# A change to a kernel

A Trainium2 kernel in raw Bass. Each change is traced through the code before it is run; then its result is given, and at the end why.

## The inputs

From the reference program:

~~~python
D_MODEL = 1024
BATCH = 1
SEQ = 512
DEPTH = 2
CHUNK = 64
EPS = 1e-6
ROPE_THETA = 10000.0
MASK_VALUE = -1e30
A_HEADS = 8
A_KV_HEADS = 2
A_HEAD_DIM = 64
A_WIDTH = A_HEADS * A_HEAD_DIM
A_KV_WIDTH = A_KV_HEADS * A_HEAD_DIM
WINDOW = 128
WINDOW_CHUNKS = WINDOW // CHUNK
B_GROUPS = 8
B_GROUP_DIM = 64
B_WIDTH = B_GROUPS * B_GROUP_DIM
B_BLOCK = 128
C_HEADS = 4
C_KEY_DIM = 128
C_VAL_DIM = 128
C_WIDTH = C_HEADS * C_KEY_DIM
N_BRANCH = 3
BRANCH_WIDTH = 512
IN_SIZES = (A_WIDTH, A_KV_WIDTH, A_KV_WIDTH, A_WIDTH,
            B_WIDTH, B_WIDTH, B_WIDTH,
            C_WIDTH, C_WIDTH, C_WIDTH, C_WIDTH,
            N_BRANCH * D_MODEL)
IN_WIDTH = sum(IN_SIZES)
SPLIT_IDX = tuple(int(i) for i in np.cumsum(IN_SIZES)[:-1])
kernel_name = "hybrid_swa_gmlp_hgrn2_block"
_drawn_inputs = setup_inputs
def setup_inputs(seed: int = 0) -> dict:
    key = jax.random.key(seed)
    ks = jax.random.split(key, 16)
    f32 = jnp.float32
    x = jax.random.normal(ks[0], (BATCH, SEQ, D_MODEL), f32)
    offsets = jax.random.randint(ks[1], (BATCH, 1), 0, 1024, dtype=jnp.int32)
    positions = (offsets + jnp.arange(SEQ, dtype=jnp.int32)[None, :]).astype(jnp.int32)
    w_in = jax.random.normal(ks[2], (DEPTH, D_MODEL, IN_WIDTH), f32) * D_MODEL ** -0.5
    b_merge = jax.random.normal(ks[3], (DEPTH, N_BRANCH, D_MODEL), f32) * 0.1
    w_branch = jax.random.normal(ks[4], (DEPTH, N_BRANCH, BRANCH_WIDTH, D_MODEL), f32) * BRANCH_WIDTH ** -0.5
    w_out = jax.random.normal(ks[5], (DEPTH, D_MODEL, D_MODEL), f32) * (0.5 * D_MODEL ** -0.5)
    norm_g = 1.0 + 0.05 * jax.random.normal(ks[6], (DEPTH, D_MODEL), f32)
    final_g = 1.0 + 0.05 * jax.random.normal(ks[7], (D_MODEL,), f32)
    attn_sinks = 0.5 * jax.random.normal(ks[8], (DEPTH, A_HEADS), f32)
    sp_w = jax.random.normal(ks[9], (DEPTH, B_GROUPS, B_BLOCK, B_BLOCK), f32) * (0.5 * B_BLOCK ** -0.5)
    sp_b = 1.0 + 0.1 * jax.random.normal(ks[10], (DEPTH, B_GROUPS, B_BLOCK), f32)
    sp_ln_g = 1.0 + 0.05 * jax.random.normal(ks[11], (DEPTH, B_WIDTH), f32)
    sp_ln_b = 0.05 * jax.random.normal(ks[12], (DEPTH, B_WIDTH), f32)
    hgrn_lb = jax.random.normal(ks[13], (DEPTH, C_WIDTH), f32)
    hgrn_norm_g = 1.0 + 0.05 * jax.random.normal(ks[14], (DEPTH, C_WIDTH), f32)
    return {"x": x, "positions": positions, "w_in": w_in, "b_merge": b_merge,
            "w_branch": w_branch, "w_out": w_out, "norm_g": norm_g, "final_g": final_g,
            "attn_sinks": attn_sinks, "sp_w": sp_w, "sp_b": sp_b, "sp_ln_g": sp_ln_g,
            "sp_ln_b": sp_ln_b, "hgrn_lb": hgrn_lb, "hgrn_norm_g": hgrn_norm_g}
def setup_inputs(seed=0):
    import zlib
    import numpy as np
    out = dict(_drawn_inputs(seed))
    spreads = {}
    factors = {'b_merge': 5.188,
     'attn_sinks': 62.35,
     'sp_b': 3.819,
     'sp_ln_g': 21.896,
     'sp_ln_b': 22.33,
     'hgrn_norm_g': 5.009}
    for name, (base, spread) in spreads.items():
        noise = np.random.default_rng([zlib.crc32(name.encode()), seed]).standard_normal(out[name].shape)
        drawn = base * np.exp(spread * noise) if base else spread * noise
        out[name] = __import__('jax').numpy.asarray(drawn.astype(out[name].dtype))
    for name, factor in factors.items():
        out[name] = (out[name] * factor).astype(out[name].dtype)
    return out
~~~

## The kernel

This version passes the check below. Parts that the changes do not touch are left out, as marked.

~~~python
from contextlib import ExitStack
import numpy as np
import concourse.bass as bass
from concourse import mybir
DEPTH, T, D = 2, 512, 1024
P = 128
KT = D // P
TB = T // P
A_HEADS, HD = 8, 64
EPS = 1e-6
ROPE_THETA = 10000.0
MASK_VALUE = -1e30
AQ, AK, AV, AG, BU, BV, BG, CQ, CF, CI, CG, MG = (
    int(v) for v in np.cumsum([0, 512, 128, 128, 512, 512, 512, 512, 512, 512, 512, 512]))
UC = 256
KB = 1024
UNITS = ([("q", 0), ("q", 1), ("k", 0), ("v", 0)]
         + [(k, p) for p in range(2) for k in ("cf", "cq", "ci")]
         + [("bv", 0), ("bv", 1), ("ag", 0), ("ag", 1), ("bu", 0), ("bu", 1)]
         + [("bg", 0), ("bg", 1), ("cg", 0), ("cg", 1)]
         + [(k, p * 3 + n) for p in range(4) for n in range(3) for k in ("merge", "mix")]
         + [("out", o) for o in range(4)])
NU = len(UNITS)
JOBS = [(u, t) for u in range(NU) for t in range(1 if UNITS[u][0] in ("k", "v") else 2)]
NJ = len(JOBS)
KIND = [UNITS[u][0] for u, _ in JOBS]
FIRST = {UNITS[u]: n for n, (u, t) in enumerate(JOBS) if t == 0}
JOBS_TO = [max(n for n, (v, _) in enumerate(JOBS) if v == u) + 1 for u in range(NU)]
BY_VECTOR = ("cf", "cq", "ag", "bu", "bg", "cg", "merge", "mix", "out")
EVAC_NO = []
# ... lines 31 to 33 left out
SG_JOBS = [n for n in range(NJ) if KIND[n] in ("ag", "bu", "bg", "cg")]
GATE_JOBS = [n for n in SG_JOBS if KIND[n] != "bu"]
BRANCH = {"ag": 0, "bg": 1, "cg": 2}
LEVELS = 7
DIAG = (12, 25)
LATE = {0: 2, 1: 2, 3: 4, 4: 5}
ROPE_AT = (2, 3, 3, 4, 5)
E_POOL, E_VEC, E_OUT = (3, 7), (0, 1, 2, 4, 5, 6), (0, 1, 2, 3, 4, 5, 7, 6)
NJP = 3
WB, RB = 2, 3
assert NU % WB == 0 and NU % RB == 0
def constants():
# ... lines 46 to 56 left out
    c[:, o] = np.tile(freq, P // (HD // 2))
    c[:, o + 1] = np.where(np.arange(P) % HD < HD // 2, -2.0, 2.0)
    return c
def build(nc, x, positions, w_in, b_merge, w_branch, w_out, norm_g, final_g, attn_sinks, sp_w, sp_b,
          sp_ln_g, sp_ln_b, hgrn_lb, hgrn_norm_g, consts, out):
    f32, f32r, i32 = mybir.dt.float32, mybir.dt.float32r, mybir.dt.int32
    ALU = mybir.AluOpType
    ACT = mybir.ActivationFunctionType
    AX = mybir.AxisListType.X
    SCALE = HD ** -0.5
    NC_ = consts.shape[1]
    ctx = ExitStack()
    with ctx:
        base = [-(-nc.sbuf_base // 32) * 32]
        def region(kib):
            at = base[0]
            base[0] += int(kib * KB)
            return at
        def at(name, shape, offset, dt=f32):
            return nc.alloc_sbuf_tensor_at(name, shape, dt, offset=offset)
        XT = at("xT", [P, KT, T], region(16))
        HH = at("h_hi", [P, KT, T], r_hh := region(16), f32r)
        HL = at("h_lo", [P, KT, T], region(16), f32r)
        r_raw = region(8 * RB)
        RAW = at("w_raw", [P, RB, KT * UC], r_raw)
        WLO = at("w_lo", [P, RB, KT * UC], r_raw, f32r)
        WHI = at("w_hi", [P, WB, KT * UC], region(8 * WB), f32r)
        r_brh, r_brl = region(24), region(24)
        BRH = at("branch_hi", [P, 3, 4, T], r_brh, f32r)
        BRL = at("branch_lo", [P, 3, 4, T], r_brl, f32r)
        OX = at("branch_out", [P, 3, 4, T], r_brh)
        r_ob, r_oc3 = r_brh + 8 * KB, r_brh + 22 * KB
        SPW = at("sp_w_rows", [P, 8, P], r_ob)
        LNG = at("ln_g", [P, T], r_ob + 4 * KB)
        LNB = at("ln_b", [P, T], r_ob + 6 * KB)
        SPB = at("sp_b_rows", [P, 4, P], r_oc3)
        PR = at("probs", [P, 2, TB, P], r_brl)
        VF = at("v_a_features", [P, T], r_brl)
        VA = at("v_a", [P, TB, P], r_brl + 4 * KB)
        KP = at("k_rot", [P, T], r_brl + 6 * KB)
        BC = [at(f"decay_cum{p}", [P, 2, T], r_brl + (8 + 8 * p) * KB) for p in range(2)]
        KK = [at(f"key_c{p}", [P, 2, T], r_brl + (12 + 8 * p) * KB) for p in range(2)]
        r_scr = region(40)
        YH = at("y_hi", [P, KT, T], r_scr, f32r)
        YL = at("y_lo", [P, KT, T], r_scr + 16 * KB, f32r)
        GM = at("merge_gate", [P, 2, 2, T], r_scr + 32 * KB)
        XTOK = at("x_tokens", [P, TB, D], r_scr)
        QP = at("q_rot", [P, 4, T], r_scr)
        GV = at("gelu_v", [P, TB, T], r_scr)
        PT = at("probsT", [P, 2, T], r_scr + 8 * KB)
        WT = at("sp_wT", [P, 8, P], r_scr + 8 * KB)
        QC = [at(f"query_c{p}", [P, 2, T], r_scr + (12 + 4 * p) * KB) for p in range(2)]
        VC = at("v_c", [P, TB, T], r_scr + 20 * KB)
        XL = [at(f"level_ops{b}", [P, 2 * T], r_scr + (28 + 4 * b) * KB) for b in range(2)]
        KHT = at("k_hatT", [P, 2, 3, P], r_scr + 36 * KB)
        VB = at("v_a_even", [P, TB, P], r_scr + 36 * KB)
        E = [at(f"decay{b}", [P, 2 * T], region(4)) for b in range(2)]
        SS = at("sum_sq", [P, T], base[0] - 2 * KB)
        QS = at("q_halves_swapped", [P, 3, T], base[0] - 8 * KB)
        r_at = region(4)
        AT = at("attnT", [P, 2, T], r_at)
        R1 = at("rope_cos", [P, T], r_at)
        R2 = at("rope_sin", [P, T], r_at + 2 * KB)
        TP = at("product", [P, 2, T], r_at)
        ST = at("state", [P, 2, 3, P], region(3))
        r_sg = region(4)
        SG = at("gate", [P, 2, T], r_sg)
        QR = at("q_raw", [P, 3, T], r_sg)
        TT = at("full", [P, 2, T], region(4))
        CST = at("consts", [P, NC_], region(NC_ * 4 / KB))
        ONE = at("ones", [P, P], region(0.5))
        RS = at("rstd", [P, T], region(2))
        COS = at("cos", [P, T], region(2))
        SIN = at("sin", [P, T], region(2))
        base[0] = -(-base[0] // 32) * 32
        small = at("small", [P, 250], region(1000 / KB))
        assert DEPTH == 2
        assert base[0] <= nc.sbuf_usable_end, (base[0], nc.sbuf_usable_end)
        VL = small[:, 0:96].rearrange("p (l c) -> p l c", l=2)
        VC48 = small[:, 96:144]
        SK, NSK = small[:, 152:160], small[:, 160:168]
        MX = small[:, 168:172]
        NM = small[:, 172:180].rearrange("p (b t) -> p b t", b=2)
        SM = small[:, 180:188].rearrange("p (b t) -> p b t", b=2)
        ES = small[:, 188:196].rearrange("p (b t) -> p b t", b=2)
        DN = small[:, 196:200]
        RD = small[:, 200:204]
        BS = small[:, 204:228].rearrange("p (b s) -> p b s", b=4)
        MV = small[:, 228:236].rearrange("p (b s) -> p b s", b=4)
        RL = small[:, 236:240]
        EP = small[:, 240:241]
        PIH = small[:, 241:242]
        RT = small[:, 242:246]
        VR = at("vec_rows", [96, P], r_brl)
        LBT = at("lb_work", [P, 64], r_brl + 1 * KB)
        POSI = at("pos_int", [P, T], r_brh, i32)
        ANG = at("angle", [P, T], r_brh + 2 * KB)
        TRN = at("turns", [P, T], r_brh + 4 * KB)
        SH = at("sin_half", [P, T], r_brh + 6 * KB)
        CH = at("cos_half", [P, T], r_brh + 8 * KB)
        OUT = at("out_tokens", [P, TB, D], r_hh)
        FGB = at("final_g_rows", [P, D], r_hh + 16 * KB)
        ID = CST[:, 0:P]
        FREQ, SIGN2 = (CST[:, P + 16 * LEVELS + c:P + 16 * LEVELS + c + 1] for c in (0, 1))
        def mask(lev):
            return CST[:, P + 16 * lev:P + 16 * (lev + 1)].bitcast(mybir.dt.uint8)
        ng = VC48[:, 0:8]
        bm = VC48[:, 8:32]
        hng, lb, oml, noml = (VC48[:, c:c + 4] for c in (32, 36, 40, 44))
        PJ = [ctx.enter_context(nc.psum_tensor(f"pj{b}", [P, T], f32)) for b in range(NJP)]
        M = [ctx.enter_context(nc.psum_tensor(f"mx{b}", [P, T], f32)) for b in range(5)]
        def sem(name):
            return ctx.enter_context(nc.semaphore(name))
        layer_sems = []
        def lsem(name):
            layer_sems.append(sem(name))
            return layer_sems[-1]
        layer_done = lsem("layer_done")
        raw_in = [lsem(f"raw_in{b}") for b in range(RB)]
        side_in = lsem("side_in")
        w_hi, w_lo, w_lo_vec = lsem("w_hi"), lsem("w_lo"), lsem("w_lo_vec")
        pj_done = lsem("pj_done")
        act_evac, vec_evac = lsem("act_evac"), lsem("vec_evac")
        norm_sum, rstd_ready = lsem("norm_sum"), lsem("rstd_ready")
        vT_done, va_ready = lsem("vT_done"), lsem("va_ready")
        clamped, vb_ready, sg_ready, gm_ready = (
            lsem(n) for n in ("clamped", "vb_ready", "sg_ready", "gm_ready"))
        vec_step, act_step, pool_step = lsem("vec_step"), lsem("act_step"), lsem("pool_step")
        vecs_ready = lsem("vecs_ready")
        rope_done = lsem("rope_done")
        scores_done, negmax_ready, exp_done = lsem("scores_done"), lsem("negmax_ready"), lsem("exp_done")
        probs_ready, pT_done, pT_evac, pv_done = lsem("probs_ready"), lsem("pT_done"), lsem("pT_evac"), lsem("pv_done")
        oa_evac, first_zero = lsem("oa_evac"), lsem("first_zero")
        sig_ready, logf_ready = lsem("sig_ready"), lsem("logf_ready")
        c_keys = lsem("c_keys")
        diff_done, decay_ready, ops_ready = lsem("diff_done"), lsem("decay_ready"), lsem("ops_ready")
        lev_done, at_evac = lsem("lev_done"), lsem("at_evac")
        khat_ready, khT_done, khT_evac = lsem("khat_ready"), lsem("khT_done"), lsem("khT_evac")
        upd_done, state_ready, oc_done = lsem("upd_done"), lsem("state_ready"), lsem("oc_done")
        oc_evac, ocn_done, oc_rstd, oc_ready = lsem("oc_evac"), lsem("ocn_done"), lsem("oc_rstd"), lsem("oc_ready")
        wT_done, wT_evac, wT_ready = lsem("wT_done"), lsem("wT_evac"), lsem("wT_ready")
        ln_stats, ln_rstd, ln_scaled, gv_ready = lsem("ln_stats"), lsem("ln_rstd"), lsem("ln_scaled"), lsem("gv_ready")
        sv_done = lsem("sv_done")
        gated, br_hi, br_lo = lsem("gated"), lsem("br_hi"), lsem("br_lo")
        y_full, y_hi, y_lo = lsem("y_full"), lsem("y_hi"), lsem("y_lo")
        sq_ready, ss_added = lsem("sq_ready"), lsem("ss_added")
        first_num, last_num = layer_sems[0].num, layer_sems[-1].num
        assert last_num - first_num + 1 == len(layer_sems)
        layer_go, layer_seen = sem("layer_go"), sem("layer_seen")
        first_in = [sem(f"first_in{u}") for u in range(RB)]
        xg_hi, xg_lo = sem("xg_hi"), sem("xg_lo")
        first_hi, first_lo, first_lo_vec = sem("first_hi"), sem("first_lo"), sem("first_lo_vec")
        ss_ready = sem("ss_ready")
        x_in = [sem(f"x_in{j}") for j in range(KT // 2)]
        vec_in, cst_in, pos_in = sem("vec_in"), sem("cst_in"), sem("pos_in")
        fill_done, xT_done, xT_evac = sem("fill_done"), sem("xT_done"), sem("xT_evac")
        pro_step = sem("pro_step")
        p_half = sem("p_half")
        p_vec, p_act, p_sq, p_ss = sem("p_vec"), sem("p_act"), sem("p_sq"), sem("p_ss")
        vecT_done, p_diff, p_exp, p_trig, p_sin = sem("vecT_done"), sem("p_diff"), sem("p_exp"), sem("p_trig"), sem("p_sin")
        fg_in = sem("fg_in")
        e_sum, e_rstd, e_tr, e_scaled = (sem(n) for n in ("e_sum", "e_rstd", "e_tr", "e_scaled"))
        e_evac, e_evac_pool, out_sent = sem("e_evac"), sem("e_evac_pool"), sem("out_sent")
        def out_bank(n):
            return (M[0:4] + PJ + M[4:])[n]
        def bank_of(n):
            return M[n] if n < 2 else PJ[n % NJP]
        def evacuated(eng, n):
            which, value = EVAC_NO[n]
            eng.wait_ge(act_evac if which == "a" else vec_evac, value)
        def unit_loads(layer, u):
            kind, i = UNITS[u]
            def w(col, n):
                return w_in[layer, :, col:col + n].rearrange("(k p) c -> p k c", p=P)
            buf = RAW[:, u % RB, :].rearrange("p (k c) -> p k c", c=UC)
            if kind in ("q", "ag"):
                c0 = (AQ if kind == "q" else AG) + 2 * HD * i
                tiles = buf.rearrange("p k (j g d) -> p k g j d", j=2, g=2)
                return [(tiles[:, :, g, j, :], w(c0 + 4 * HD * g + HD * j, HD)) for g in range(2) for j in range(2)]
            if kind == "mix":
                p, n = divmod(i, 3)
                rows = w_branch[layer, n, :, p * UC:(p + 1) * UC]
                if n == 0:
                    r = rows.rearrange("(g j d) c -> g d j c", g=2, j=4)
                    return [(buf[g * HD:(g + 1) * HD, 0:4, :], r[g]) for g in range(2)]
                return [(buf[:, 0:4, :], rows.rearrange("(k p) c -> p k c", p=P))]
            if kind == "out":
                return [(buf, w_out[layer, :, i * UC:(i + 1) * UC].rearrange("(k p) c -> p k c", p=P))]
            if kind in ("k", "v"):
                return [(buf[:, :, 0:P], w(AK if kind == "k" else AV, P))]
            if kind == "merge":
                p, n = divmod(i, 3)
                return [(buf, w(MG + n * D + p * UC, UC))]
            c0 = {"cf": CF, "cq": CQ, "ci": CI, "bv": BV, "bu": BU, "bg": BG, "cg": CG}[kind]
            return [(buf, w(c0 + i * UC, UC))]
        def part(buf, u, half):
            kind = UNITS[u][0]
            kn, cn = (4 if kind == "mix" else KT), (P if kind in ("k", "v") else UC)
            return buf.rearrange("p (k c) -> p k c", c=UC)[:, half * kn // 2:(half + 1) * kn // 2, 0:cn]
        LOADS = [4 if kind in ("q", "ag") else 2 if kind == "mix" and i % 3 == 0 else 1 for kind, i in UNITS]
        def loaded(u):
            return 16 * sum(LOADS[v] for v in range(RB, u + 1) if v % RB == u % RB)
        def load_weights(eng, layer, u):
            for dst, src in unit_loads(layer, u):
                eng.dma_start(dst, src).then_inc(first_in[u], 16)
        def x_bank(k):
            return (M[2:] + PJ)[k % 6]
        block = ctx.enter_context(nc.Block())
        @block.sync
        def _(sp):
            sp.dma_start(CST[:, :], consts[:, :]).then_inc(cst_in, 16)
            for j in range(KT // 2):
                c = slice(2 * j * P, 2 * (j + 1) * P)
                sp.dma_start(XTOK[:, :, c], x[0, :, c].rearrange("(b p) d -> p b d", p=P)).then_inc(x_in[j], 16)
                if j == 1:
                    load_weights(sp, 0, 0)
            for u in range(1, RB):
                load_weights(sp, 0, u)
            sp.wait_ge(p_trig, 1)
            with sp.Fori(0, DEPTH) as layer:
                sp.wait_ge(layer_go, layer + 1)
                sp.sem_inc(layer_seen, 1)
                sp.dma_start(SPW[:, :, :], sp_w[layer].rearrange("g t s -> t g s")).then_inc(side_in, 16)
                sp.dma_start(LNG[:, :], sp_ln_g[layer].partition_broadcast(P)).then_inc(side_in, 16)
                sp.dma_start(LNB[:, :], sp_ln_b[layer].partition_broadcast(P)).then_inc(side_in, 16)
                for g in range(2):
                    sp.dma_start(SPB[g * HD:(g + 1) * HD, :, :],
                                 sp_b[layer].rearrange("(c g) t -> g c t", g=2)[g].partition_broadcast(HD))\
                      .then_inc(side_in, 16)
                sp.dma_start(SK, attn_sinks[layer].partition_broadcast(P)).then_inc(side_in, 16)
                for u in range(RB, NU):
                    sp.wait_ge(pj_done, JOBS_TO[u - RB])
                    for dst, src in unit_loads(layer, u):
                        sp.dma_start(dst, src).then_inc(raw_in[u % RB], 16)
                for u in range(RB):
                    sp.wait_ge(pj_done, JOBS_TO[NU - RB + u])
                    load_weights(sp, DEPTH - 1, u)
                sp.drain().then_inc(layer_done, 1)
            sp.wait_ge(xg_lo, (DEPTH + 1) * KT)
            sp.dma_start(FGB[:, :], final_g.partition_broadcast(P)).then_inc(fg_in, 16)
            for n in E_OUT:
                half, tb = divmod(n, TB)
                c = slice(half * T, (half + 1) * T)
                if n in E_POOL:
                    sp.wait_ge(e_evac_pool, E_POOL.index(n) + 1)
                else:
                    sp.wait_ge(e_evac, E_VEC.index(n) + 1)
                sp.dma_start(out[0, tb * P:(tb + 1) * P, c], OUT[:, tb, c]).then_inc(out_sent, 16)
            sp.wait_ge(out_sent, 16 * 2 * TB)
        @block.tensor
        def _(pe):
            pe.wait_ge(cst_in, 16)
            for k in range(KT):
                if k % 2 == 0:
                    pe.wait_ge(x_in[k // 2], 16)
                if k >= 6:
                    pe.wait_ge(xT_evac, k - 5)
                for tb in range(TB):
                    last = pe.transpose(x_bank(k)[:, tb * P:(tb + 1) * P], XTOK[:, tb, k * P:(k + 1) * P], ID)
                last.then_inc(xT_done, 1)
                if k == 1:
                    pe.wait_ge(vec_in, 16 * 4)
                    pe.transpose(M[0][:, 0:80], VR[0:80, :], CST[0:80, 0:80]).then_inc(vecT_done, 1)
            pe.wait_ge(fill_done, 1)
            def operands(n):
                u, t = JOBS[n]
                kind, i = UNITS[u]
                wh = WHI[:, u % WB, :].rearrange("p (k c) -> p k c", c=UC)
                wl = WLO[:, u % RB, :].rearrange("p (k c) -> p k c", c=UC)
                if kind == "mix":
                    return bank_of(n), wh, wl, BRH[:, i % 3], BRL[:, i % 3], 4
                if kind == "out":
                    return bank_of(n), wh, wl, YH, YL, KT
                return bank_of(n), wh, wl, HH, HL, KT
            def claim(n, layer):
                u, t = JOBS[n]
                if t == 0 and u < 2:
                    if u == 1:
                        pe.wait_ge(first_lo, 2 * layer + 2)
                    pe.wait_ge(first_lo_vec, 2 * layer + u + 1)
                elif t == 0:
                    pe.wait_ge(w_lo, u - 1)
                    pe.wait_ge(w_lo_vec, u - 1)
                if n >= NJP + 2:
                    evacuated(pe, n - NJP)
            def three(bank, wh, wl, ah, al, first, final):
                pe.matmul(bank, wh, ah, start=first, stop=False)
                pe.matmul(bank, wh, al, start=False, stop=False)
                return pe.matmul(bank, wl, ah, start=False, stop=final)
            def project_both(n, layer):
                claim(n, layer)
                claim(n + 1, layer)
                for k in range(KT):
                    if n == 0:
                        pe.wait_ge(xg_lo, layer * KT + k + 1)
                        if k == KT // 2:
                            pe.wait_ge(first_lo, 2 * layer + 1)
                        if k == KT - 1:
                            pe.wait_ge(layer_go, layer + 1)
                    else:
                        pe.wait_ge(y_lo, k + 1)
                    for t in range(2):
                        bank, wh, wl, ah, al, kn = operands(n + t)
                        c = slice(t * P, (t + 1) * P)
                        last = three(bank[:, :], wh[:, k, c], wl[:, k, c], ah[:, k, :], al[:, k, :],
                                     k == 0, k == KT - 1)
                        if k == KT - 1:
                            last.then_inc(pj_done, 1)
            def project(n, layer):
                claim(n, layer)
                u, t = JOBS[n]
                kind, i = UNITS[u]
                bank, wh, wl, ah, al, kn = operands(n)
                if kind in ("ci", "bv"):
                    for b in range(2):
                        tok = slice((2 * t + b) * P, (2 * t + b + 1) * P)
                        for k in range(KT):
                            last = three(bank[:, b * UC:(b + 1) * UC], ah[:, k, tok], al[:, k, tok],
                                         wh[:, k, :], wl[:, k, :], k == 0, k == KT - 1)
                    last.then_inc(pj_done, 1)
                    return
                if kind == "mix" and i < 3 and t == 0:
                    pe.wait_ge(br_lo, 4 * (i + 1))
                c = slice(t * P, (t + 1) * P)
                for k in range(kn):
                    last = three(bank[:, :], wh[:, k, c], wl[:, k, c], ah[:, k, :], al[:, k, :],
                                 k == 0, k == kn - 1)
                last.then_inc(pj_done, 1)
            def transpose_values():
                evacuated(pe, FIRST[("v", 0)])
                for tb in range(TB):
                    last = pe.transpose(M[2][:, tb * P:(tb + 1) * P], VF[:, tb * P:(tb + 1) * P], ID)
                last.then_inc(vT_done, 1)
            def scores(i):
                j, g = divmod(i, 2)
                if i == 0:
                    pe.wait_ge(rope_done, 5)
                else:
                    pe.wait_ge(exp_done, i)
                d = slice(g * HD, (g + 1) * HD)
                for tb in range(TB):
                    q0 = tb * P
                    pe.matmul(M[0][64:128, q0:q0 + P], QP[d, j, q0 + 64:q0 + P], KP[d, q0:q0 + P],
                              start=True, stop=True)
                    last = pe.matmul(M[0][0:64, q0:q0 + 64], QP[d, j, q0:q0 + 64], KP[d, q0:q0 + 64],
                                     start=True, stop=True)
                    if tb > 0:
                        last = pe.matmul(M[0][0:64, q0 + 64:q0 + P], QP[d, j, q0:q0 + 64], KP[d, q0 - 64:q0],
                                         start=True, stop=True)
                last.then_inc(scores_done, 1)
            def transpose_probs(i):
                pe.wait_ge(probs_ready, i + 1)
                if i >= 1:
                    pe.wait_ge(pT_evac, i)
                for tb in range(TB):
                    last = pe.transpose(M[1][:, tb * P:(tb + 1) * P], PR[:, i % 2, tb, :], ID)
                last.then_inc(pT_done, 1)
# ... lines 414 to 428 left out
            def diagonal(p):
                evacuated(pe, FIRST[("cq", p)] + 1)
                pe.wait_ge(c_keys, p + 1)
                if p == 1:
                    pe.wait_ge(oc_rstd, 1)
                for hh in range(2):
                    for tb in range(TB):
                        b = slice(tb * P, (tb + 1) * P)
                        last = pe.matmul(M[3 + hh][:, b], KK[p][:, hh, b], QC[p][:, hh, b], start=True, stop=True)
                last.then_inc(lev_done, 1)
# ... lines 439 to 450 left out
            def transpose_khat(p):
                pe.wait_ge(khat_ready, p + 1)
                pe.wait_ge(at_evac, (LEVELS + 1) * (p + 1))
                for hh in range(2):
                    for c in range(3):
                        last = pe.transpose(M[3 + hh][:, c * P:(c + 1) * P], KK[p][:, hh, c * P:(c + 1) * P], ID)
                last.then_inc(khT_done, 1)
            def state_updates(p):
                pe.wait_ge(khT_evac, p + 1)
                evacuated(pe, FIRST[("ci", p)] + 1)
                for hh in range(2):
                    h = 2 * p + hh
                    for c in range(3):
                        last = pe.matmul(M[3 + hh][:, c * P:(c + 1) * P], KHT[:, hh, c, :],
                                         VC[:, c, h * P:(h + 1) * P], start=True, stop=True)
                last.then_inc(upd_done, 1)
# ... lines 467 to 478 left out
            def head_norm(p):
                pe.wait_ge(oc_evac, p + 1)
                for hh in range(2):
                    last = pe.matmul(M[3 + hh][:, :], ONE[:, :], AT[:, hh, :], start=True, stop=True)
                last.then_inc(ocn_done, 1)
            def transpose_spatial():
                pe.wait_ge(side_in, 16 * 6)
                pe.wait_ge(pT_evac, A_HEADS)
                for g in range(8):
                    last = pe.transpose(M[g // 4][:, (g % 4) * P:(g % 4 + 1) * P], SPW[:, g, :], ID)
                last.then_inc(wT_done, 1)
# ... lines 490 to 556 left out
            def chained(ins):
                steps[0] += 1
                ins.then_inc(act_step, 1)
                act.wait_ge(act_step, steps[0])
# ... lines 561 to 565 left out
            def scaled_hi(k, layer):
                return act.activation(HH[:, k, :], XT[:, k, :], ACT.Copy, scale=VL[:, layer, k:k + 1])
            def split_first(u, value):
                act.wait_ge(first_in[u], value)
                for half in range(2):
                    act.activation(part(WHI[:, u, :], u, half), part(RAW[:, u, :], u, half), ACT.Copy)\
                       .then_inc(first_hi, 1)
# ... lines 573 to 587 left out
            def rsqrt(dst, src, scale):
                chained(act.activation(dst, src, ACT.Ln, bias=EP, scale=scale))
                return act.activation(dst, dst, ACT.Exp, scale=-0.5)
            def split_hi(u, layer):
                if u < RB:
                    act.wait_ge(first_in[u], 16 * LOADS[u] * (layer + 1))
                else:
                    act.wait_ge(raw_in[u % RB], loaded(u))
                if u >= WB:
                    act.wait_ge(pj_done, JOBS_TO[u - WB])
                for half in range(2):
                    act.activation(part(WHI[:, u % WB, :], u, half), part(RAW[:, u % RB, :], u, half), ACT.Copy)\
                       .then_inc(w_hi, 1)
# ... lines 601 to 627 left out
            def values():
                act.wait_ge(vT_done, 1)
                for b in range(TB):
                    last = act.activation(VA[:, b, :], M[2][:, b * P:(b + 1) * P], ACT.Copy, scale=RT[:, b:b + 1])
                last.then_inc(va_ready, 1)
            def gate(n):
                s = SG_JOBS.index(n)
                evacuated(act, n)
                fn = ACT.Gelu_apprx_tanh if KIND[n] == "bu" else ACT.Silu
                act.activation(SG[:, s % 2, :], SG[:, s % 2, :], fn).then_inc(sg_ready, 1)
            def merge_gate(n):
                u, t = JOBS[n]
                i = UNITS[u][1]
                p, b = divmod(i, 3)
                c = 8 * b + 2 * p + t
                evacuated(act, n)
                act.activation(GM[:, i % 2, t, :], GM[:, i % 2, t, :], ACT.Sigmoid, bias=bm[:, c:c + 1])\
                   .then_inc(gm_ready, 1)
# ... lines 646 to 657 left out
            def probsT_out(i):
                act.wait_ge(pT_done, i + 1)
                if i >= 2:
                    act.wait_ge(pv_done, i - 1)
                act.activation(PT[:, i % 2, :], M[1][:, :], ACT.Copy).then_inc(pT_evac, 1)
            def forget(p):
                act.wait_ge(clamped, p + 1)
                act.activation(KK[p][:, :, :], BC[p][:, :, :], ACT.Sigmoid).then_inc(sig_ready, 1)
                act.wait_ge(sig_ready, p + 1)
                for hh in range(2):
                    h = 2 * p + hh
                    last = act.activation(BC[p][:, hh, :], KK[p][:, hh, :], ACT.Ln,
                                          bias=lb[:, h:h + 1], scale=oml[:, h:h + 1])
                last.then_inc(logf_ready, 1)
            def decay_exp(p, lev):
                act.wait_ge(diff_done, (LEVELS + 1) * p + lev + 1)
                act.activation(E[lev % 2][:, :], E[lev % 2][:, :], ACT.Exp).then_inc(decay_ready, 1)
            def block_exp(p):
                act.wait_ge(diff_done, (LEVELS + 1) * (p + 1))
                act.wait_ge(ops_ready, LEVELS * (p + 1))
                act.activation(E[1][:, 0:6 * P], E[1][:, 0:6 * P], ACT.Exp)
                act.activation(E[0][:, :], BC[p][:, :, :].rearrange("p h t -> p (h t)"), ACT.Exp)\
                   .then_inc(decay_ready, 1)
            def khatT_out(p):
                act.wait_ge(khT_done, p + 1)
                if p == 1:
                    act.wait_ge(upd_done, 1)
                for hh in range(2):
                    last = act.activation(KHT[:, hh, :, :], M[3 + hh][:, 0:3 * P].rearrange("p (c d) -> p c d", c=3),
                                          ACT.Copy)
                last.then_inc(khT_evac, 1)
            def recurrent_evac(p):
                act.wait_ge(oc_done, p + 1)
                for hh in range(2):
                    act.activation(OX[:, 2, 2 * p + hh, :], M[3 + hh][:, :], ACT.Copy)
                    last = act.activation(AT[:, hh, :], M[3 + hh][:, :], ACT.Square)
                last.then_inc(oc_evac, 1)
            def head_rstd(p):
                act.wait_ge(ocn_done, p + 1)
                for hh in range(2):
                    last = act.activation(AT[:, hh, :], M[3 + hh][:, :], ACT.Ln, bias=EP, scale=1.0 / P)
                chained(last)
                act.activation(AT[:, :, :], AT[:, :, :], ACT.Exp, scale=-0.5).then_inc(oc_rstd, 1)
            def spatialT_out():
                act.wait_ge(wT_done, 1)
                act.wait_ge(pv_done, A_HEADS)
                for b in range(2):
                    last = act.activation(WT[:, 4 * b:4 * b + 4, :],
                                          M[b][:, :].rearrange("p (g t) -> p g t", g=4), ACT.Copy)
                last.then_inc(wT_evac, 1)
            def ln_rsqrt():
                act.wait_ge(ln_stats, 1)
                rsqrt(RL, MV[:, :, 1], 1.0).then_inc(ln_rstd, 1)
            def branch_hi(n):
                gi = GATE_JOBS.index(n)
                act.wait_ge(gated, SG_JOBS.index(n) + 1)
                kind = KIND[n]
                ct = n - FIRST[(kind, 0)]
                act.activation(BRH[:, BRANCH[kind], ct, :], TT[:, gi % 2, :], ACT.Copy).then_inc(br_hi, 1)
            def y_high(m):
                act.wait_ge(y_full, m + 1)
                act.activation(YH[:, m, :], TT[:, m % 2, :], ACT.Copy).then_inc(y_hi, 1)
            def next_x(m):
                evacuated(act, FIRST[("out", 0)] + m)
                if m >= 2:
                    act.wait_ge(ss_added, m - 1)
                act.activation(TP[:, m % 2, :], XT[:, m, :], ACT.Square).then_inc(sq_ready, 1)
                scaled_hi(m, DEPTH - 1).then_inc(xg_hi, 1)
            def token_rstd():
                act.wait_ge(norm_sum, 1)
                act.activation(RT, M[3][:, 0:TB], ACT.Ln, bias=EP, scale=1.0 / D)
                chained(act.activation(RS[:, :], M[4][:, :], ACT.Ln, bias=EP, scale=1.0 / D))
                act.activation(RT, RT, ACT.Exp, scale=-0.5)
                act.activation(RS[:, :], RS[:, :], ACT.Exp, scale=-0.5).then_inc(rstd_ready, 1)
                act.wait_ge(rstd_ready, 1)
# ... lines 733 to 779 left out
            for n in E_POOL:
                half, tb = divmod(n, TB)
                act.wait_ge(e_rstd, 1)
                act.wait_ge(e_tr, n + 1)
                act.activation(OUT[:, tb, half * T:(half + 1) * T], out_bank(n)[:, :], ACT.Copy,
                               scale=RT[:, tb:tb + 1]).then_inc(e_scaled, 1)
        @block.gpsimd
        def _(pool):
            pool.memset(ONE[:, :], 1.0)
            pool.memset(EP, EPS)
            pool.memset(PIH, float(np.pi / 2)).then_inc(fill_done, 1)
            pool.sem_inc(layer_go, 1)
            def sub(dst, full, hi):
                return pool.tensor_tensor(out=dst, in0=full, in1=hi.bitcast(f32), op=ALU.subtract)
            def split_lo(u):
                pool.wait_ge(w_hi, 2 * (u - 1) - 1)
                sub(part(WLO[:, u % RB, :], u, 0), part(RAW[:, u % RB, :], u, 0), part(WHI[:, u % WB, :], u, 0))\
                    .then_inc(w_lo, 1)
            def split_first(u, value):
                pool.wait_ge(first_hi, value)
                sub(part(WLO[:, u, :], u, 1), part(RAW[:, u, :], u, 1), part(WHI[:, u, :], u, 1))\
                    .then_inc(first_lo, 1)
            split_first(0, 2)
            for k in range(KT):
                pool.wait_ge(xT_evac, k + 1)
                if k >= 2:
                    pool.wait_ge(p_ss, k - 1)
                pool.tensor_tensor(out=TP[:, k % 2, :], in0=XT[:, k, :], in1=XT[:, k, :], op=ALU.mult)\
                    .then_inc(p_sq, 1)
            split_first(1, 4)
            def ln_affine():
                pool.wait_ge(side_in, 16 * 6)
                pool.wait_ge(ln_scaled, 1)
                pool.tensor_tensor(out=GV[:, :, :], in0=GV[:, :, :], op=ALU.mult,
                                   in1=LNG[:, :].unsqueeze(1).to_broadcast([P, TB, T])).then_inc(pool_step, 1)
                pool.wait_ge(pool_step, 1)
                pool.tensor_tensor(out=GV[:, :, :], in0=GV[:, :, :], op=ALU.add,
                                   in1=LNB[:, :].unsqueeze(1).to_broadcast([P, TB, T])).then_inc(gv_ready, 1)
            def branch_lo(n):
                gi = GATE_JOBS.index(n)
                pool.wait_ge(br_hi, gi + 1)
                kind = KIND[n]
                ct = n - FIRST[(kind, 0)]
                if kind == "bg" and ct == 0:
                    pool.wait_ge(oc_done, 1)
                if kind == "cg" and ct == 0:
                    pool.wait_ge(oc_done, 2)
                sub(BRL[:, BRANCH[kind], ct, :], TT[:, gi % 2, :], BRH[:, BRANCH[kind], ct, :]).then_inc(br_lo, 1)
            def y_low(m):
                pool.wait_ge(y_hi, m + 1)
                sub(YL[:, m, :], TT[:, m % 2, :], YH[:, m, :]).then_inc(y_lo, 1)
            phase = {n: [] for n in range(NJ + 4)}
            phase[23].append((ln_affine,))
            for n in GATE_JOBS:
                phase[n + 2].append((branch_lo, n))
            for m in range(KT):
                phase[FIRST[("mix", 3 * (m // 2) + 2)] + 1 + m % 2].append((y_low, m))
            with pool.Fori(0, DEPTH) as layer:
                for n in range(NJ + 4):
                    if n < NJ and n > 0 and JOBS[n][1] == 0 and JOBS[n][0] + 1 < NU:
                        split_lo(JOBS[n][0] + 1)
                    for f, *a in phase[n]:
                        f(*a)
                split_first(0, 4 * layer + 6)
                split_first(1, 4 * layer + 8)
                pool.drain()
                pool.wait_ge(layer_done, 4)
                pool.sem_clear(range(first_num, last_num + 1))
                pool.sem_inc(layer_go, 1)
            pool.wait_ge(fg_in, 16)
            for i, n in enumerate(E_POOL):
                half, tb = divmod(n, TB)
                c = slice(half * T, (half + 1) * T)
                pool.wait_ge(e_scaled, i + 1)
                pool.tensor_tensor(out=OUT[:, tb, c], in0=OUT[:, tb, c], in1=FGB[:, c], op=ALU.mult)\
                    .then_inc(e_evac_pool, 1)
        @block.vector
        def _(dve):
            steps = [0]
            def chained(ins):
                steps[0] += 1
                ins.then_inc(vec_step, 1)
                dve.wait_ge(vec_step, steps[0])
            psteps = [0]
            def pchain(ins):
                psteps[0] += 1
                ins.then_inc(pro_step, 1)
                dve.wait_ge(pro_step, psteps[0])
            dve.wait_ge(vecT_done, 1)
            for c, cn, r0 in ((0, 8, 0), (8, 24, 16), (32, 4, 64)):
                last = dve.tensor_copy(VL[:, :, c:c + cn],
                                       M[0][:, r0:r0 + 2 * cn].rearrange("p (l c) -> p l c", l=2))
            last.then_inc(p_vec, 1)
            pchain(dve.tensor_copy(LBT[:, 24:32], M[0][:, 72:80]))
            dve.wait_ge(p_vec, 1)
            L0, L1, mx = LBT[:, 24:28], LBT[:, 28:32], LBT[:, 0:4]
            pchain(dve.tensor_tensor(out=mx, in0=L0, in1=L1, op=ALU.max))
            dve.tensor_tensor(out=LBT[:, 4:8], in0=L0, in1=mx, op=ALU.subtract)
            dve.tensor_tensor(out=LBT[:, 8:12], in0=L1, in1=mx, op=ALU.subtract).then_inc(p_diff, 1)
            two_pi = 2.0 * np.pi
            def angles():
                dve.wait_ge(pos_in, 16)
                dve.wait_ge(cst_in, 16)
                pchain(dve.tensor_copy(ANG[:, :], POSI[:, :]))
                pchain(dve.tensor_scalar(ANG[:, :], ANG[:, :], FREQ, None, ALU.mult))
                magic = 1.5 * 2.0 ** 23
                pchain(dve.tensor_scalar(TRN[:, :], ANG[:, :], float(1.0 / two_pi), magic, ALU.mult, ALU.add))
                pchain(dve.tensor_scalar(TRN[:, :], TRN[:, :], -magic, None, ALU.add))
            def reduced_angles():
                c1 = 6.28125
                c2 = float(np.float32(np.round((two_pi - c1) * 2.0 ** 21) / 2.0 ** 21))
                c3 = float(np.float32(two_pi - c1 - c2))
                for c in (c1, c2, c3):
                    pchain(dve.scalar_tensor_tensor(out=ANG[:, :], in0=TRN[:, :], scalar=-c, in1=ANG[:, :],
                                                    op0=ALU.mult, op1=ALU.add))
                pchain(dve.tensor_scalar(ANG[:, :], ANG[:, :], 0.5, None, ALU.mult))
                dve.scalar_tensor_tensor(out=TRN[:, :], in0=ANG[:, :], scalar=-1.0, in1=ANG[:, :],
                                         op0=ALU.mult, op1=ALU.max).then_inc(p_half, 1)
            def scaled_lo(k, layer, value):
                dve.wait_ge(xg_hi, value)
                return dve.scalar_tensor_tensor(out=HL[:, k, :], in0=XT[:, k, :], scalar=VL[:, layer, k:k + 1],
                                                in1=HH[:, k, :].bitcast(f32), op0=ALU.mult, op1=ALU.subtract)
            def split_first(u, value):
                dve.wait_ge(first_hi, value)
                dve.tensor_tensor(out=part(WLO[:, u, :], u, 0), in0=part(RAW[:, u, :], u, 0),
                                  in1=part(WHI[:, u, :], u, 0).bitcast(f32), op=ALU.subtract).then_inc(first_lo_vec, 1)
            def square_added(k):
                dve.wait_ge(p_sq, k + 1)
                if k == 0:
                    dve.tensor_copy(SS[:, :], TP[:, 0, :]).then_inc(p_ss, 1)
                    return
                dve.wait_ge(p_ss, k)
                add = dve.tensor_tensor(out=SS[:, :], in0=SS[:, :], in1=TP[:, k % 2, :], op=ALU.add)
                add.then_inc(ss_ready if k == KT - 1 else p_ss, 1)
            for k in range(KT):
                if k == 2:
                    angles()
                if k == 4:
                    split_first(0, 1)
                scaled_lo(k, 0, k + 1).then_inc(xg_lo, 1)
                if k == 7:
                    reduced_angles()
                if k >= 2:
                    square_added(k - 2)
            square_added(KT - 2)
            square_added(KT - 1)
            split_first(1, 3)
            dve.wait_ge(p_exp, 1)
            e0, e1, sm, p0, p1 = (LBT[:, c:c + 4] for c in (12, 16, 32, 36, 40))
            pchain(dve.tensor_tensor(out=sm, in0=e0, in1=e1, op=ALU.add))
            pchain(dve.reciprocal(sm, sm))
            pchain(dve.tensor_tensor(out=p0, in0=e0, in1=sm, op=ALU.mult))
            pchain(dve.tensor_tensor(out=p1, in0=e1, in1=sm, op=ALU.mult))
            pchain(dve.tensor_tensor(out=p1, in0=p0, in1=p1, op=ALU.add))
            pchain(dve.tensor_tensor(out=VL[:, 0, 36:40], in0=p0, in1=p0, op=ALU.subtract))
            pchain(dve.tensor_tensor(out=VL[:, 1, 36:40], in0=p1, in1=p0, op=ALU.subtract))
            pchain(dve.tensor_scalar(VL[:, :, 36:40], VL[:, :, 36:40], 0.0, 1.0, ALU.max, ALU.min))
            pchain(dve.tensor_scalar(VL[:, :, 40:44], VL[:, :, 36:40], -1.0, 1.0, ALU.mult, ALU.add))
            pchain(dve.tensor_scalar(VL[:, :, 44:48], VL[:, :, 40:44], -1.0, None, ALU.mult))
            dve.wait_ge(p_sin, 1)
            pchain(dve.tensor_tensor(out=SIN[:, :], in0=SH[:, :], in1=CH[:, :], op=ALU.mult))
            pchain(dve.tensor_scalar(SIN[:, :], SIN[:, :], SIGN2, None, ALU.mult))
            pchain(dve.tensor_tensor(out=COS[:, :], in0=SH[:, :], in1=SH[:, :], op=ALU.mult))
            dve.tensor_scalar(COS[:, :], COS[:, :], -2.0, 1.0, ALU.mult, ALU.add).then_inc(p_trig, 1)
            dve.wait_ge(p_trig, 1)
            def evac(n):
                u, t = JOBS[n]
                kind, i = UNITS[u]
                if kind not in BY_VECTOR:
                    return
                src = bank_of(n)[:, :]
                dve.wait_ge(pj_done, n + 1)
                if kind in ("cf", "cq"):
                    dst = (BC if kind == "cf" else QC)[i]
                    dve.tensor_tensor(out=dst[:, t, :], in0=src, in1=RS[:, :], op=ALU.mult).then_inc(vec_evac, 1)
                elif n in SG_JOBS:
                    s = SG_JOBS.index(n)
                    if s >= 2:
                        dve.wait_ge(gated, s - 1)
                    else:
                        dve.wait_ge(rope_done, 5)
                    dve.tensor_tensor(out=SG[:, s % 2, :], in0=src, in1=RS[:, :], op=ALU.mult).then_inc(vec_evac, 1)
                elif kind == "merge":
                    if i >= 2:
                        evacuated(dve, FIRST[("mix", i - 2)] + t)
                    dve.tensor_tensor(out=GM[:, i % 2, t, :], in0=src, in1=RS[:, :], op=ALU.mult)\
                       .then_inc(vec_evac, 1)
                elif kind == "mix":
                    p, b = divmod(i, 3)
                    dve.wait_ge(gm_ready, 2 * i + t + 1)
                    if b == 0:
                        if p == 0:
                            dve.wait_ge(br_lo, 12)
                            dve.wait_ge(oc_ready, 2)
                        else:
                            dve.wait_ge(y_lo, 2 * p)
                        dve.tensor_tensor(out=TT[:, t, :], in0=src, in1=GM[:, i % 2, t, :], op=ALU.mult)\
                           .then_inc(vec_evac, 1)
                        return
                    dve.tensor_tensor(out=TP[:, t, :], in0=src, in1=GM[:, i % 2, t, :], op=ALU.mult)\
                       .then_inc(vec_evac, 1)
                    evacuated(dve, n)
                    add = dve.tensor_tensor(out=TT[:, t, :], in0=TT[:, t, :], in1=TP[:, t, :], op=ALU.add)
                    if b == 2:
                        add.then_inc(y_full, 1)
                    else:
                        chained(add)
                else:
                    m = 2 * i + t
                    dve.tensor_tensor(out=XT[:, m, :], in0=src, in1=XT[:, m, :], op=ALU.add).then_inc(vec_evac, 1)
            def split_lo(u):
                dve.wait_ge(w_hi, 2 * (u - 1))
                dve.tensor_tensor(out=part(WLO[:, u % RB, :], u, 1), in0=part(RAW[:, u % RB, :], u, 1),
                                  in1=part(WHI[:, u % WB, :], u, 1).bitcast(f32), op=ALU.subtract).then_inc(w_lo_vec, 1)
            def rope(r):
                evacuated(dve, r)
                if r >= 1:
                    dve.wait_ge(rope_done, r)
                else:
                    dve.wait_ge(rstd_ready, 1)
                dst = QP[:, r, :] if r < 4 else KP[:, :]
                dve.tensor_tensor(out=R1[:, :], in0=QR[:, r % 3, :], in1=COS[:, :], op=ALU.mult)
                chained(dve.tensor_tensor(out=R2[:, :], in0=QS[:, r % 3, :], in1=SIN[:, :], op=ALU.mult))
                chained(dve.tensor_tensor(out=R1[:, :], in0=R1[:, :], in1=R2[:, :], op=ALU.add))
                dve.tensor_tensor(out=dst, in0=R1[:, :], in1=RS[:, :], op=ALU.mult).then_inc(rope_done, 1)
            def values_even():
                dve.wait_ge(va_ready, 1)
                dve.tensor_copy(VB[0:64, :, :], VA[0:64, :, :])
                dve.tensor_copy(VB[64:128, 1:TB, :], VA[64:128, 0:TB - 1, :]).then_inc(vb_ready, 1)
            def clamp(p):
                evacuated(dve, FIRST[("cf", p)] + 1)
                dve.tensor_scalar(BC[p][:, :, :], BC[p][:, :, :], -44.0, None, ALU.max).then_inc(clamped, 1)
            def neg_max(i):
                head = i // 2 + 4 * (i % 2)
                dve.wait_ge(scores_done, i + 1)
                chained(dve.memset(M[0][0:64, 64:128], MASK_VALUE))
                if i >= 1:
                    dve.wait_ge(negmax_ready, i)
                chained(dve.reduce_max(MX, M[0][:, :].rearrange("p (b k) -> p b k", b=TB), AX))
                if i >= 2:
                    dve.wait_ge(exp_done, i - 1)
                dve.tensor_scalar(NM[:, i % 2, :], MX, -SCALE, NSK[:, head:head + 1], ALU.mult, ALU.min)\
                   .then_inc(negmax_ready, 1)
            def normalise(i):
                dve.wait_ge(exp_done, i + 1)
                if i >= 1:
                    dve.wait_ge(probs_ready, i)
                chained(dve.tensor_tensor(out=DN, in0=SM[:, i % 2, :], in1=ES[:, i % 2, :], op=ALU.add))
                chained(dve.reciprocal(RD, DN))
                dve.tensor_tensor(out=PR[:, i % 2, :, :], in0=PR[:, i % 2, :, :],
                                  in1=RD.unsqueeze(2).to_broadcast([P, TB, P]), op=ALU.mult).then_inc(probs_ready, 1)
            def attn_out(j):
                dve.wait_ge(pv_done, 2 * j + 2)
                dve.tensor_copy(OX[:, 0, j, :], M[2][:, :]).then_inc(oa_evac, 1)
            def keys_and_sums(p):
                dve.wait_ge(logf_ready, p + 1)
                for hh in range(2):
                    h = 2 * p + hh
                    dve.tensor_scalar(KK[p][:, hh, :], KK[p][:, hh, :], noml[:, h:h + 1], oml[:, h:h + 1],
                                      ALU.mult, ALU.add)
                for hh in range(2):
                    for tb in range(TB):
                        b = BC[p][:, hh, tb * P:(tb + 1) * P]
                        last = dve.tensor_tensor_scan(b, ONE[:, :], b, 0.0, ALU.mult, ALU.add)
                last.then_inc(c_keys, 1)
                dve.wait_ge(c_keys, p + 1)
            def halves(a, s):
                return a.rearrange("p (b u s) -> p b u s", u=2, s=s)
            def diffs(p, lev):
                s = 64 >> lev
                b = halves(BC[p][:, :, :].rearrange("p h t -> p (h t)"), s)
                e = halves(E[lev % 2][:, :], s)
                if (p, lev) == (0, 0):
                    dve.wait_ge(rope_done, 5)
                elif lev >= 2:
                    dve.wait_ge(ops_ready, LEVELS * p + lev - 1)
                elif p == 1:
                    dve.wait_ge(state_ready, 1)
                mid = b[:, :, 0, s - 1:s].to_broadcast([P, 1024 // (2 * s), s])
                dve.tensor_tensor(out=e[:, :, 0, :], in0=mid, in1=b[:, :, 0, :], op=ALU.subtract)
                dve.tensor_tensor(out=e[:, :, 1, :], in0=b[:, :, 1, :], in1=mid, op=ALU.subtract).then_inc(diff_done, 1)
# ... lines 1061 to 1098 left out
            def block_diffs(p):
                b = BC[p][:, :, :].rearrange("p h (c t) -> p h c t", t=P)
                dve.wait_ge(ops_ready, LEVELS * (p + 1) - 1)
                for hh in range(2):
                    last = dve.tensor_tensor(out=E[1][:, hh * 3 * P:(hh + 1) * 3 * P].rearrange("p (c t) -> p c t", t=P),
                                             in0=b[:, hh, 0:3, P - 1:P].to_broadcast([P, 3, P]),
                                             in1=b[:, hh, 0:3, :], op=ALU.subtract)
                last.then_inc(diff_done, 1)
# ... lines 1107 to 1131 left out
            def head_scaled(p):
                dve.wait_ge(oc_rstd, p + 1)
                for hh in range(2):
                    h = 2 * p + hh
                    last = dve.scalar_tensor_tensor(out=OX[:, 2, h, :], in0=OX[:, 2, h, :], scalar=hng[:, h:h + 1],
                                                    in1=AT[:, hh, :], op0=ALU.mult, op1=ALU.mult)
                last.then_inc(oc_ready, 1)
            def spatial_mask():
                dve.wait_ge(wT_evac, 1)
                dve.memset(WT[64:128, :, 0:64], 0.0).then_inc(wT_ready, 1)
            def layer_norm_stats():
                evacuated(dve, FIRST[("bv", 1)] + 1)
                for tb in range(TB):
                    last = dve.bn_stats(BS[:, tb, :], GV[:, tb, :])
                chained(last)
                for tb in range(TB):
                    last = dve.bn_aggr(MV[:, tb, :], BS[:, tb, :])
                last.then_inc(ln_stats, 1)
            def layer_norm_scale():
                dve.wait_ge(ln_rstd, 1)
                for tb in range(TB):
                    last = dve.tensor_scalar(GV[:, tb, :], GV[:, tb, :], MV[:, tb, 0:1], RL[:, tb:tb + 1],
                                             ALU.subtract, ALU.mult)
                last.then_inc(ln_scaled, 1)
# ... lines 1156 to 1191 left out
            def sinks():
                dve.wait_ge(side_in, 16 * 6)
                chained(dve.tensor_scalar(NSK, SK, -1.0, None, ALU.mult))
# ... lines 1195 to 1257 left out
_INS = ["x", "positions", "w_in", "b_merge", "w_branch", "w_out", "norm_g", "final_g", "attn_sinks", "sp_w",
        "sp_b", "sp_ln_g", "sp_ln_b", "hgrn_lb", "hgrn_norm_g"]
def kernel(**inputs):
# ... lines 1261 to 1267 left out
    args = {n[3:]: nc.dram_tensor(n, a.shape, _mybir.dt.from_np(a.dtype), kind="ExternalInput").ap()
            for n, a in arrays.items()}
    o = nc.dram_tensor("out_0", (1, T, D), _mybir.dt.float32, kind="ExternalOutput").ap()
# ... lines 1271 to 1273 left out
~~~

## The check

Each version is built for the chip and then run in the instruction-level simulator with its race detector on. The run must end, and the outputs must be finite and agree with the reference within bounds. A version can fail by a data race, a semaphore race, a deadlock, NaN or inf, wrong values, a read of memory that it has not written, or a refusal by the build. The simulator fills memory that was never written with NaN and refuses most reads of bytes that still belong to an earlier tile.

## Change 1, to the kernel above

~~~diff
--- before.py
+++ after.py
@@ -917,7 +917,7 @@
                 if k == 4:
                     split_first(0, 1)
                 scaled_lo(k, 0, k + 1).then_inc(xg_lo, 1)
-                if k == 7:
+                if k == 1:
                     reduced_angles()
                 if k >= 2:
                     square_added(k - 2)
~~~

### Trace

1. The diff has one hunk, in the vector prologue loop `for k in range(KT)`. `if k == 7:` becomes `if k == 1:`, so `reduced_angles()` is issued in trip 1. It touches ANG (r_brh + 2 KiB), TRN (r_brh + 4 KiB), and the semaphores `pro_step` (through `pchain`) and `p_half`. No shape or index changes.

2. Order of the two helpers. `angles()` is called under `if k == 2:`, at the top of trip 2. In trip 1 the body is now `scaled_lo(1, 0, 2)`, then `reduced_angles()`. So the reduction is issued before `angles()`. Previously trip 2 came before trip 7.

3. What does `reduced_angles` read first? `dve.scalar_tensor_tensor(out=ANG, in0=TRN, scalar=-c, in1=ANG, ...)`. The writers of ANG are `pchain(dve.tensor_copy(ANG[:, :], POSI[:, :]))` and the `FREQ` multiply, both in `angles()`; those of TRN are the two `tensor_scalar` lines there, and the last line of `reduced_angles`. In trip 1 none has been issued on the vector queue.

4. Could another name have written those bytes? The block r_brh holds BRH, OX and, inside it, SPW, LNG, LNB at r_ob = r_brh + 8 KiB and up, and SPB at r_brh + 22 KiB. ANG covers 2 to 4 KiB, TRN 4 to 6 KiB, SH 6 to 8, CH 8 to 10. BRH is written by `branch_hi` and OX by `attn_out` and `recurrent_evac`, all inside the layers. SPW, LNG and LNB loads start only after `sp.wait_ge(p_trig, 1)`, and start at 8 KiB anyway. POSI at 0 to 2 KiB is a different range. XTOK lies in r_scr, and VR and LBT in r_brl. So bytes 2 to 6 KiB of r_brh have no printed writer before trip 1. Part of the scalar engine's prologue is left out (lines 573 to 587); its work on these names, released by `p_half` and signalled by `p_sin`, would write SH and CH, which are other ranges. `POSI` loading is not printed either, yet its tile ends at r_brh + 2 KiB.

5. Is anything stopping the vector engine before that read? Trip 0: `scaled_lo(0, 0, 1)` waits `xg_hi >= 1`. Trip 1: waits `xg_hi >= 2`. These come from the scalar prologue, which is unprinted, but in the unchanged order trip 1 already passed there. The vector waits ahead of them, `vecT_done`, `p_vec` and the `pchain` counts, are unchanged. Is `psteps` still consistent? `pchain` numbers in issue order, so the first reduction takes the next value and waits for its own increment; the total is the same. No deadlock arises before the read.

6. What does the read meet? The check states that the simulator fills never-written memory with NaN and refuses a read of memory the version has not written. The first `scalar_tensor_tensor`, with scalar -6.28125, takes NaN from TRN and ANG. Whether it stops as an uninitialised read or as a NaN result is the remaining question. ANG and TRN are allocated through `alloc_sbuf_tensor_at`, with no earlier tile's data beneath them. A refusal is stated for bytes that still belong to an earlier tile; unwritten memory is filled with NaN. In that reading, the operand is NaN and the instruction's output is NaN on every schedule, at this very instruction.

7. Does a race come before it? `p_half` now fires in trip 1, while `angles()` in trip 2 rewrites ANG and TRN. A reader of ANG released by `p_half`, in the unprinted scalar code, would then overlap `tensor_copy(ANG, POSI)` with no order between them. That comes after the NaN read, and depends on unseen lines. Within the vector engine the chain waits order the accesses, except the last, `then_inc(p_half, 1)` without a wait: it reads ANG, and the first write of `angles()` later rewrites ANG after waits that do not name it. That too is later than the first read.

8. Were the race not flagged, the sines would come from NaN angles or from unreduced ones, and the rotation of q and k would be spoilt. All these follow the first fault.

9. Weighing: the certain and earliest event is the `scalar_tensor_tensor` of trip 1 reading TRN and ANG before any write, meeting NaN filler. Between a report of NaN and a report of an unwritten read, the raw allocation over no earlier tile speaks for NaN turning up in that operand; the unwritten read remains the close alternative. The forecast is failure with NaN on the way.

Verdict before the run: it produces NaN or inf (chance of passing: 2 in 100).

### Result

The version read memory that it had not written, or went out of bounds.

~~~text
RuntimeError: Attempt to read data for sbuf tensor turns_107 (id: 64) accessed memory that's uninitialized
~~~

## Trying a fix

Step 6 names this read: the message's `turns` tensor is TRN, `in0` of the first `scalar_tensor_tensor` in `reduced_angles()`. The repair must issue `angles()` first; moving it to trip 1, ahead of `scaled_lo`, keeps the early reduction that the change wanted.

~~~diff
--- before.py
+++ after.py
@@ -913,5 +913,5 @@
                 add.then_inc(ss_ready if k == KT - 1 else p_ss, 1)
             for k in range(KT):
-                if k == 2:
+                if k == 1:
                     angles()
                 if k == 4:
~~~

In trip 1 `angles()` now writes ANG and TRN, each write awaited through `pchain`, before `reduced_angles()` reads them, and no later printed vector line rewrites either. The `pro_step` total is unchanged. The risk is the earlier wait on `pos_in`: the left-out load of POSI might sit behind something that needs `xg_lo` from trip 1, a deadlock. It is likely issued near the start, so a pass is expected. Chance of passing: 93 in 100.

The patched version passed the check.

The pass confirms that the order of the two helpers was the fault; the patched version was not run on a chip. It cures the fault and keeps the reduction in trip 1. It gives up the later place of the `pos_in` wait, which now precedes `scaled_lo` of trip 1. Moving `reduced_angles()` to `k == 2` would, by the printed order, also put it after `angles()`; that version was not run. "no later printed vector line rewrites either" is false of the bytes: `attn_out` writes them in the layers. The place of the POSI load was a guess.

## Why change 1 failed

The deciding rule, that for most instructions a read of unwritten memory is refused, comes from the check and the message. Before the change, `if k == 7:` put the reduction five trips after `angles()` on the same queue, so both operands had been written.

A chip would likely give wrong values too (inferred, not run): the reduction would work on leftover bytes and release `p_half`, then `angles()` would overwrite `ANG` and `TRN`, and nothing printed reduces the real angles afterwards. What the scalar engine then reads is in left-out lines.

The trace in hindsight. The forecast manner of failing was wrong: the read itself was refused. Steps 2 and 3 decided it.

Step 6 opens with the rule that held, then leaves it for a false reading: "the operand is NaN and the instruction's output is NaN on every schedule". The check also lists a read of memory never written as a failure, and the simulator refused this one as uninitialized. Step 9 repeats it: "speaks for NaN turning up in that operand".

Step 3 is false in "The writers of ANG are": the three `scalar_tensor_tensor` and the 0.5 multiply in `reduced_angles()` write it too; the slip is harmless, since none of them has run before the first read. Step 4 is incomplete in "OX by `attn_out` and `recurrent_evac`": `head_scaled` writes `OX` too, also inside the layers, so its conclusion stands.

Steps 4, 5, 7 and 8 leaned on left-out scalar lines. The patched version lacks step 7's overlap, since `p_half` follows `angles()` there.

To carry over. When a change moves a helper call to another trip of an unrolled loop, find the trip that issues the helper writing its operands; if it comes later on the same queue and nothing else has written those bytes before, expect the simulator, for most instructions, to refuse the first read as uninitialized rather than pass NaN on.
